# A change to a kernel

A Trainium2 kernel in raw Bass. Each change is traced through the code before it is run; then its result is given, and at the end why.

## The inputs

From the reference program:

~~~python
D_MODEL = 1024
BATCH = 1
SEQ = 1024
DEPTH = 1
MIX_WIDTH = D_MODEL
ATT_WIDTH = MIX_WIDTH // 2
SGU_WIDTH = MIX_WIDTH - ATT_WIDTH
DIFF_HEADS = 4
DIFF_HEAD_DIM = ATT_WIDTH // DIFF_HEADS // 2
DIFF_VALUE_DIM = 2 * DIFF_HEAD_DIM
ROPE_DIM = DIFF_HEAD_DIM // 4
ROPE_THETA = 500000.0
QBLOCK = 128
SGU_GROUPS = 4
SGU_GROUP_WIDTH = SGU_WIDTH // SGU_GROUPS
CHUNK = 128
Q_COLS = DIFF_HEADS * 2 * DIFF_HEAD_DIM
K_COLS = DIFF_HEADS * 2 * DIFF_HEAD_DIM
V_COLS = DIFF_HEADS * DIFF_VALUE_DIM
IN_COLS = Q_COLS + K_COLS + V_COLS + 2 * SGU_WIDTH
N_GROUPS = 4
EXPERTS_PER_GROUP = 8
N_EXPERTS = N_GROUPS * EXPERTS_PER_GROUP
TOP_K_IN_GROUP = 2
D_FF_EXPERT = D_MODEL // 2
RMS_EPS = 1e-6
NEG_INF = -1e30
kernel_name = "hymba_diffattn_sgu_hmoe_layer"
~~~

The reference program's inputs, by name, type and shape:

~~~text
x: float32 [1, 1024, 1024]
positions: int32 [1, 1024]
norm_mix_g: float32 [1, 1024]
w_in: float32 [1, 1024, 2560]
q_norm_g: float32 [1, 64]
k_norm_g: float32 [1, 64]
lambda_q1: float32 [1, 64]
lambda_k1: float32 [1, 64]
lambda_q2: float32 [1, 64]
lambda_k2: float32 [1, 64]
diff_out_norm_g: float32 [1, 128]
sgu_ln_g: float32 [1, 512]
sgu_ln_b: float32 [1, 512]
sgu_w: float32 [1, 4, 128, 128]
sgu_b: float32 [1, 4, 128]
sgu_out_norm_g: float32 [1, 4, 128]
w_out: float32 [1, 1024, 1024]
norm_ffn_g: float32 [1, 1024]
router_group_w: float32 [1, 1024, 4]
router_group_b: float32 [1, 4]
router_expert_w: float32 [1, 1024, 32]
router_expert_b: float32 [1, 32]
expert_w_gate: float32 [1, 32, 1024, 512]
expert_w_up: float32 [1, 32, 1024, 512]
expert_w_down: float32 [1, 32, 512, 1024]
~~~

## The kernel

This version passes the check below. Parts that the changes do not touch are left out, as marked.

~~~python
from contextlib import ExitStack
import numpy as np
import concourse.bass as bass
from concourse import mybir
ALU = mybir.AluOpType
ACT = mybir.ActivationFunctionType
AX = mybir.AxisListType
F32 = mybir.dt.float32
F32R = mybir.dt.float32r
BF16 = mybir.dt.bfloat16
I32 = mybir.dt.int32
P = 128
BANK = 512
KB = 1024
D = 1024
SEQ = 1024
T = SEQ // P
KD = D // P
H = 4
DH = 64
QK = 2 * H
ROPE = DH // 4
HALF = ROPE // 2
THETA = 500000.0
G = 4
WB = 512
NB_IN = 5
EPS = 1e-6
LAMBDA_INIT = 0.2
NEG = -1e30
NG, EG = 4, 8
NE = NG * EG
F = 512
OVER = 2 * SEQ // P - 1
NT = NE + OVER + 2
NTHR = SEQ // P - 1
ROUNDS = ((0, 2), (2, 6), (6, OVER))
EMPTY = 1 << 20
SV, SU, Q, K, V = range(5)
COLUMN = {Q: 0, K: 1, V: 2, SU: 3, SV: 4}
STEPS = NB_IN * KD
CHUNKS = 6
AHEAD = 5
CHUNK = 3 * D * F // CHUNKS // P
PROBS = 3
RAW, RING = 8, 4
def build(nc, x, positions, norm_mix_g, w_in, q_norm_g, k_norm_g, lambda_q1, lambda_k1, lambda_q2,
# ... lines 48 to 51 left out
    with ctx:
        hn2_dram = nc.dram_tensor("hn2_rows", [SEQ, D], F32).ap()
        y_dram = nc.dram_tensor("expert_rows", [2 * SEQ, D], F32).ap()
        base = -(-nc.sbuf_base // 64) * 64
        A = base + 31 * KB
        B = A + 64 * KB
        C = B + 80 * KB
        at_const = [base]
        def place(name, shape, dt, offset):
            return nc.alloc_sbuf_tensor_at(name, shape, dt, offset=offset)
        def const(name, shape, dt):
            size = int(np.prod(shape[1:])) * (2 if dt == BF16 else 4)
            t = place(name, shape, dt, at_const[0])
            at_const[0] += -(-size // 32) * 32
            assert at_const[0] <= A, name
            return t
# ... lines 68 to 104 left out
        sq = const("sq", [P, 2, WB], F32)
        rp = const("rp", [P, 4, QK, HALF], F32)
        nmax = const("nmax", [P, 2 * H * T], F32)
        lsum = const("lsum", [P, H * T, 2], F32)
        linv = const("linv", [P, H * T, 2], F32)
        mixc = const("mixc", [P, H * T], F32)
        hn_hi = place("hn_hi", [P, KD, SEQ], F32R, A)
        hn_lo = place("hn_lo", [P, KD, SEQ], F32R, A + 32 * KB)
        qT = place("qT", [P, H, SEQ], F32, A)
        kT = place("kT", [P, H, SEQ], F32, A + 16 * KB)
        att = place("att", [P, T, WB], F32, A + 32 * KB)
        h = place("h", [P, T, D], F32, A)
        hn2 = place("hn2", [P, 2, D], F32, B + 40 * KB)
        sq2 = place("sq2", [P, D], F32, at_gmix)
        hnT2 = place("hnT2", [P, KD, P], F32, at_ln)
        lg = place("lg", [P, T, NG + NE], F32, at_sq)
        actT_hi = place("actT_hi", [P, F // P, P], F32R, A + 36 * KB)
        actT_lo = place("actT_lo", [P, F // P, P], F32R, A + 52 * KB)
        q = place("q", [P, T, WB], F32, B)
        k = place("k", [P, T, WB], F32, B + 16 * KB)
        v = place("v", [P, T, WB], F32, B + 32 * KB)
        sv = place("sv", [P, T, WB], F32, B + 48 * KB)
        su = place("su", [P, T, WB], F32, B + 64 * KB)
        xin = place("xin", [P, T, D], F32, B + 40 * KB)
        xs = place("xs", [P, 2, D], F32, B + 16 * KB)
        sq1 = place("sq1", [P, D], F32, B + 24 * KB)
        wsm = place("wsm", [P, G, P], F32, B + 32 * KB)
        prob = place("prob", [P, PROBS, 2, SEQ], F32, B)
        probT = place("probT", [P, 2, T, P], F32, B + 48 * KB)
        mix_hi = place("mix_hi", [P, 2, KD, P], F32R, B)
        mix_lo = place("mix_lo", [P, 2, KD, P], F32R, B + 8 * KB)
        w_raw = place("w_raw", [P, RAW, WB], F32, C)
        w_hi = place("w_hi", [P, RING, WB], F32R, C + 16 * KB)
        w_lo = place("w_lo", [P, RING, WB], F32R, C + 24 * KB)
        wo_raw = place("wo_raw", [P, KD, D], F32, C)
        wo_lo = place("wo_lo", [P, KD, D], F32R, C)
        wo_hi = [place(f"wo_hi{kk}", [P, D], F32R, at + 4 * KB * (kk % n)) for kk, (at, n) in
                 enumerate(4 * [(A + 48 * KB, 4)] + 2 * [(B + 24 * KB, 2)] + 2 * [(B + 56 * KB, 2)])]
        ew_raw = place("ew_raw", [P, CHUNKS, CHUNK], F32, B)
        ew_lo = place("ew_lo", [P, CHUNKS, CHUNK], F32R, B)
        ew_hi = place("ew_hi", [P, CHUNKS, CHUNK], F32R, B + CHUNKS * CHUNK * 4)
        xg = place("xg", [P, D], F32, C + 16 * KB)
        xT_hi = place("xT_hi", [P, KD, P], F32R, C + 20 * KB)
        xT_lo = place("xT_lo", [P, KD, P], F32R, A + 48 * KB)
        y = place("y", [P, D], F32, C + 24 * KB)
        gact = place("gact", [P, F], F32, C + 28 * KB)
        hid = place("hid", [P, F], F32, C + 30 * KB)
        yin = place("yin", [P, T, 2, D], F32, B)
        R = A + 38 * KB
        at_r = [R]
        def scratch(name, shape, dt=F32):
            size = int(np.prod(shape[1:])) * (2 if dt == BF16 else 4)
            t = place(name, shape, dt, at_r[0])
            at_r[0] += -(-size // 32) * 32
            assert at_r[0] <= A + 48 * KB, name
            return t
        r8 = {n: scratch(n, [P, T]) for n in ("gmax", "gsum", "pgrp", "grank", "m1", "r1", "m2", "r2", "dm", "e2",
                                                "den", "gate1", "gate2")}
        gd = scratch("gd", [P, T, NG])
        grk = scratch("grk", [P, T, NG])
# ... lines 165 to 198 left out
        PS = [ctx.enter_context(nc.psum_tensor(f"ps{i}", [P, 2 * BANK], F32)) for i in range(4)]
        def bank(i):
            return PS[i // 2][:, BANK * (i % 2):BANK * (i % 2) + BANK]
        def q_bank(t):
            return bank(6 - 2 * (t % 2))
        def k_bank(t):
            return bank(7 - 2 * (t % 2))
        def sem(name):
            return ctx.enter_context(nc.semaphore(name))
# ... lines 208 to 222 left out
        qk_turned, qT_done, kT_done, sg_ready, sg_gated, sg_done = (
            sem(n) for n in ("qk_turned", "qT_done", "kT_done", "sg_ready", "sg_gated", "sg_done"))
        s_ready, max_done, exp_done, a_ready, a_turned, aT_done, o_ready, o_done = (
            sem(n) for n in ("s_ready", "max_done", "exp_done", "a_ready", "a_turned", "aT_done", "o_ready", "o_done"))
        att_done = sem("att_done")
        mix_turned, mix_hi_done, mix_lo_done = sem("mix_turned"), sem("mix_hi_done"), sem("mix_lo_done")
        wo_hi_done, wo_lo_done, mixed = sem("wo_hi_done"), sem("wo_lo_done"), sem("mixed")
        h_ready, ss2_ready, hn2_ready = sem("h_ready"), sem("ss2_ready"), sem("hn2_ready")
        hn2_out = [sem("hn2_out0"), sem("hn2_out1")]
# ... lines 232 to 249 left out
        def w_slice(s):
            c = w_cols[s // KD]
            return w_in[0, (s % KD) * P:(s % KD + 1) * P, c * WB:(c + 1) * WB]
        def expert_chunk(e, c):
            w = (expert_w_gate, expert_w_up, expert_w_down)[c // 2]
            rows = w.shape[2] // 2
            return w[0, bass.ds(e, 1), (c % 2) * rows:(c % 2 + 1) * rows, :].rearrange("o (k p) n -> p (o k) n", p=P)
        def by_row(ew, c):
            return ew[:, c, :].rearrange("p (k n) -> p k n", n=F if c < 4 else D)
        SMALL = [(lng[:, :], sgu_ln_g.broadcast_to([P, WB])), (lnb[:, :], sgu_ln_b.broadcast_to([P, WB])),
                 (gsgu[:, :], sgu_out_norm_g.rearrange("l g d -> l (g d)").broadcast_to([P, WB])),
# ... lines 261 to 272 left out
        def done_groups(u):
            return sum(-(-(w // H + 1) // 4) for w in range(u + 1))
        def more_tiles(engine, tile, first=0):
            for start, end in ROUNDS:
                e = engine.value_load(eidi[0:1, 0, start:start + 1], min_val=0, max_val=NE)
                with engine.If(e < NE):
                    with engine.Fori(first + start, first + end) as o:
                        e = engine.value_load(eidi[0:1, 0, bass.ds(o - first if first else o, 1)], min_val=0,
                                              max_val=NE)
                        with engine.If(e < NE):
                            tile(o)
        norm_at = {12: (su, 0), 13: (att, 0), 14: (su, 1), 16: (att, 1), 17: (su, 2), 18: (att, 2), 19: (su, 3),
                   20: (su, 4), 21: (att, 3), 22: (su, 5), 23: (su, 6), 24: (su, 7), 25: (att, 4), 27: (att, 5),
                   31: (att, 6), 32: (att, 7)}
        normed = list(norm_at.values())
        block = ctx.enter_context(nc.Block())
        @block.sync
# ... lines 290 to 317 left out
            def load_more(o):
                weights = sp.value_load(eidi[0:1, 1, bass.ds(o, 1)], min_val=0, max_val=NE - 1)
                for c in range(CHUNKS):
                    sp.wait_ge(chunk_used, CHUNKS * (NE - 1) + CHUNKS * o + c + 1)
                    sp.dma_start(by_row(ew_raw, c), expert_chunk(weights, c)).then_inc(ew_in[c], 16)
# ... lines 323 to 331 left out
        def _(pool):
            steps = [0]
            def link(ins):
                steps[0] += 1
                ins.then_inc(pool_step, 1)
                pool.wait_ge(pool_step, steps[0])
            pool.memset(onesb[:, :], 1.0).then_inc(made, 1)
# ... lines 339 to 351 left out
            def rstd(dst, src, n):
                link(pool.tensor_scalar(dst, src, 1.0 / n, EPS, ALU.mult, ALU.add))
                return pool.tensor_tensor(dst, dst, half[:, 0:dst.shape[1]], ALU.pow)
# ... lines 355 to 372 left out
            def rotate(n):
# ... lines 374 to 384 left out
                pool.wait_ge(pool_step, steps[0])
                pool.tensor_tensor(x1, rp[:, 0], rp[:, 1], ALU.subtract).then_inc(qk_done, 1)
                pool.tensor_tensor(x2, rp[:, 2], rp[:, 3], ALU.add).then_inc(qk_done, 1)
            pool.wait_ge(sin_done, 2)
# ... lines 389 to 395 left out
            rotate(2 * T - 1)
            for kk in range(KD):
                pool.wait_ge(wo_hi_done, kk + 1)
                pool.tensor_tensor(wo_lo[:, kk, :], wo_raw[:, kk, :], wo_hi[kk][:, :].bitcast(F32), ALU.subtract)\
                    .then_inc(wo_lo_done, 1)
            for i, (m, t) in enumerate(normed):
                mt = m[:, t, :].rearrange("p (g d) -> p g d", d=P)
# ... lines 403 to 407 left out
                if m is su:
                    pool.tensor_tensor(su[:, t, :], su[:, t, :], gsgu[:, :], ALU.mult).then_inc(sg_done, 1)
                else:
                    pool.tensor_tensor(mt, mt, gatt[:, :].unsqueeze(1).broadcast_to([P, H, P]), ALU.mult)\
                        .then_inc(att_done, 1)
# ... lines 413 to 428 left out
            for c in range(AHEAD):
                pool.wait_ge(ew_hi_done, c + 1)
                pool.tensor_tensor(ew_lo[:, c, :], ew_raw[:, c, :], ew_hi[:, c, :].bitcast(F32), ALU.subtract)\
                    .then_inc(ew_lo_done, 1)
            pool.wait_ge(slots_ready, 1)
            last_token, last_row = pool.to_reg(SEQ - 1), pool.to_reg(2 * SEQ - 1)
            def fetch_rows(i, is_set, times):
                pool.tensor_copy(idx1[:, :], slots[:, bass.ds(i, 1), 0]).then_inc(is_set, 1)
                for b in range(2):
                    pool.wait_ge(hn2_out[b], 16 * T // 2)
                pool.wait_ge(is_set, times)
                pool.indirect_dma_start(
                    out=xg[:, :], out_offset=None, in_=hn2_dram,
                    in_offset=bass.IndirectOffsetOnAxis(ap=idx1[:, 0:1], axis=0),
                    bounds_check=last_token, oob_is_err=False).then_inc(rows_in, 16)
# ... lines 444 to 468 left out
        def _(act):
            def copy(dst, src):
                return nc.scalar.activation(dst, src, ACT.Copy)
            def square_x(t):
                act.wait_ge(x_in[t], 16)
                if t:
                    act.wait_ge(ss_ready, t)
                nc.scalar.activation(sq1[:, :], xin[:, t, :], ACT.Square,
                                     accum_out=ss[:, t:t + 1]).then_inc(ss_ready, 1)
            def split_w(s):
                act.wait_ge(w_in_sem[s % RAW], 16 * (s // RAW + 1))
                if s >= RING:
                    act.wait_ge(w_used, s - RING + 1)
                copy(w_hi[:, s % RING, :], w_raw[:, s % RAW, :]).then_inc(w_hi_done, 1)
            for t in range(3):
                square_x(t)
            for t in range(T):
                if t + 3 < T:
                    square_x(t + 3)
                act.wait_ge(x_turned, t + 1)
                copy(hn_hi[:, :, P * t:P * t + P], PS[t % 2][:, :].rearrange("p (k n) -> p k n", n=P))\
                    .then_inc(hn_hi_done, 1)
            for s in range(RING):
# ... lines 492 to 497 left out
            def evacuate(j):
                for t in range(T):
                    if t < T - 1:
                        act.wait_ge(acc_ready, (T - 1) * j + t + 1)
                    else:
                        act.wait_ge(w_used, KD * (j + 1))
                    dst = {SV: sv, SU: su, Q: q, K: k, V: v}[j]
                    nc.scalar.activation(dst[:, t, :], bank(t), ACT.Gelu if j in (SV, SU) else ACT.Copy)\
                        .then_inc(acc_out, 1)
            for s in range(STEPS):
# ... lines 508 to 510 left out
                    split_w(s + RING)
            for t in range(T):
                act.wait_ge(qk_turned, 2 * t + 1)
                copy(qT[:, :, P * t:P * t + P], q_bank(t).rearrange("p (h n) -> p h n", n=P)).then_inc(qT_done, 1)
            def exponentials(u, m):
                n = u // H + 1
                act.wait_ge(max_done, 2 * u + m + 1)
                if u >= PROBS:
                    act.wait_ge(a_turned, done_groups(u - PROBS))
                nc.scalar.activation(prob[:, u % PROBS, m, 0:P * n], PS[(2 * u + m) % 3][:, 0:P * n], ACT.Exp,
                                     bias=nmax[:, 2 * u + m:2 * u + m + 1],
                                     accum_out=lsum[:, u, m:m + 1]).then_inc(exp_done, 1)
            def turned_out(u, group):
                w = min(4, u // H + 1 - 4 * group)
                act.wait_ge(a_turned, done_groups(u - 1) + group + 1)
                if u >= 2:
                    act.wait_ge(o_ready, u - 1)
                copy(probT[:, u % 2, 4 * group:4 * group + w, :],
                     bank(6)[:, 0:P * w].rearrange("p (k n) -> p k n", n=P)).then_inc(aT_done, 1)
            def sum_squares(i):
                m, t = normed[i]
                if m is su:
                    act.wait_ge(sg_gated, 2 * G if t >= T // 2 else G)
                else:
                    act.wait_ge(o_done, H * (t + 1))
                act.wait_ge(inv_done, max(2 * T, 2 * T + i - 1))
                for g in range(H):
                    nc.scalar.activation(sq[:, i % 2, P * g:P * g + P], m[:, t, P * g:P * g + P], ACT.Square,
                                         accum_out=sums[:, i % 2, g:g + 1]).then_inc(sums_done, 1)
            act.wait_ge(wo_in, 16)
            exponentials(0, 0)
            exponentials(0, 1)
            for u in range(H * T):
                if u + 1 < H * T:
                    exponentials(u + 1, 0)
                turned_out(u, 0)
                if u + 1 < H * T:
                    exponentials(u + 1, 1)
                if u >= H * T // 2:
                    turned_out(u, 1)
                if u < KD:
                    copy(wo_hi[u][:, :], wo_raw[:, u, :]).then_inc(wo_hi_done, 1)
                if u in norm_at:
                    sum_squares(list(norm_at).index(u))
            sum_squares(2 * T - 1)
            def upper_mixed(t):
                act.wait_ge(mix_turned, t + 1)
                copy(mix_hi[:, t % 2, :, :], PS[0][:, :].rearrange("p (k n) -> p k n", n=P))\
                    .then_inc(mix_hi_done, 1)
            def second_norm(t):
                act.wait_ge(h_ready, 2 * t + 2)
                if t:
                    act.wait_ge(ss2_ready, t)
                nc.scalar.activation(sq2[:, :], h[:, t, :], ACT.Square,
                                     accum_out=ss2[:, t:t + 1]).then_inc(ss2_ready, 1)
            def norm_out(t):
                act.wait_ge(hn2_ready, t + 1)
                act.dma_start(hn2_dram[P * t:P * t + P, :], hn2[:, t % 2, :]).then_inc(hn2_out[t % 2], 16)
                act.wait_ge(h_turned, t + 1)
                if t:
                    act.wait_ge(logits, t)
                copy(hnT2[:, :, :], PS[1][:, :].rearrange("p (k n) -> p k n", n=P)).then_inc(hT_done, 1)
            upper_mixed(0)
            for t in range(T + 1):
                if t:
                    second_norm(t - 1)
                if t + 1 < T:
                    upper_mixed(t + 1)
                if t:
                    norm_out(t - 1)
            def split_chunks(i, chunks):
                for c in chunks:
                    act.wait_ge(ew_in[c], 16 * i + 16)
                    copy(ew_hi[:, c, :], ew_raw[:, c, :]).then_inc(ew_hi_done, 1)
            def turn_rows(i):
                act.wait_ge(rows_turned, i + 1)
                copy(xT_hi[:, :, :], PS[1][:, :].rearrange("p (k n) -> p k n", n=P)).then_inc(xT_hi_done, 1)
            def tile(i, ahead):
                act.wait_ge(chunk_used, CHUNKS * i + 2)
                nc.scalar.activation(gact[:, :], bank(0), ACT.Silu).then_inc(silu_done, 1)
                split_chunks(i, range(AHEAD, CHUNKS))
                act.wait_ge(hid_turned, i + 1)
                copy(actT_hi[:, :, :], bank(4).rearrange("p (k n) -> p k n", n=P)).then_inc(actT_hi_done, 1)
                turn_rows(i + 1)
                if ahead:
                    split_chunks(i + 1, range(AHEAD - 1))
                act.wait_ge(chunk_used, CHUNKS * i + CHUNKS)
                act.wait_ge(idx2_set, i + 1)
                copy(y[:, 0:BANK], bank(6)).then_inc(ya_done, 1)
                if ahead:
                    split_chunks(i + 1, range(AHEAD - 1, AHEAD))
            act.wait_ge(mixed, 2 * T)
# ... lines 603 to 612 left out
            def one_more(o):
                split_chunks(o + NE, range(AHEAD))
                tile(o + NE, False)
            more_tiles(act, one_more)
        @block.vector
        def _(dve):
            steps = [0]
            def link(ins):
                steps[0] += 1
                ins.then_inc(dve_step, 1)
                dve.wait_ge(dve_step, steps[0])
            def residual(t, b):
                if b == 0:
                    dve.wait_ge(hx_in[t], 16)
                dve.wait_ge(mixed, 2 * t + b + 1)
                dst = h[:, t, BANK * b:BANK * b + BANK]
                dve.tensor_tensor(dst, bank(4 + b), dst, ALU.add).then_inc(h_ready, 1)
            def take_logits(t):
                dve.wait_ge(logits, t + 1)
                dve.tensor_tensor(lg[:, t, :], bank(6 + t % 2)[:, 0:NG + NE], rbias[:, :], ALU.add).then_inc(lg_done, 1)
            dve.wait_ge(gmix_in, 16)
            def scale_x(t):
                dve.wait_ge(rs_ready, t + 1)
                if t >= 2:
                    dve.wait_ge(x_turned, t - 1)
                dve.scalar_tensor_tensor(out=xs[:, t % 2, :], in0=xin[:, t, :], scalar=rs[:, t:t + 1],
                                         in1=gmix[:, :], op0=ALU.mult, op1=ALU.mult).then_inc(xs_ready, 1)
            def lower(dst, turned, hi, t):
                return dve.tensor_tensor(dst[:, :, P * t:P * t + P],
                                         turned.rearrange("p (k n) -> p k n", n=P),
                                         hi[:, :, P * t:P * t + P].bitcast(F32), ALU.subtract)
            scale_x(0)
            for t in range(T):
                if t + 1 < T:
                    scale_x(t + 1)
                dve.wait_ge(hn_hi_done, t + 1)
                lower(hn_lo, PS[t % 2][:, :], hn_hi, t).then_inc(hn_lo_done, 1)
            def split_w(s):
                dve.wait_ge(w_hi_done, s + 1)
                dve.tensor_tensor(w_lo[:, s % RING, :], w_raw[:, s % RAW, :], w_hi[:, s % RING, :].bitcast(F32),
                                  ALU.subtract).then_inc(w_lo_done, 1)
            for s in range(RING):
                split_w(s)
# ... lines 656 to 661 left out
            ROUND = 1.5 * 2.0 ** 23
# ... lines 663 to 665 left out
            link(dve.tensor_scalar(turns, turns, ROUND, None, ALU.add))
            link(dve.tensor_scalar(turns, turns, ROUND, None, ALU.subtract))
            for c in (T1, T2, float(np.float32(T3))):
                link(dve.scalar_tensor_tensor(out=a0, in0=turns, scalar=-c, in1=a0, op0=ALU.mult, op1=ALU.add))
            LIM = 3.1415925
# ... lines 671 to 677 left out
            dve.wait_ge(lam_exp, 1)
            link(dve.tensor_tensor(lam[:, 4:5], lam[:, 3:4], lam[:, 2:3], ALU.subtract))
            link(dve.tensor_scalar(lam[:, 5:6], lam[:, 4:5], -LAMBDA_INIT, None, ALU.add))
            dve.wait_ge(ws_turned, 1)
            dve.tensor_copy(wsT[:, :, :], bank(7).rearrange("p (g n) -> p g n", n=P)).then_inc(ws_out, 1)
            def layer_norm(t):
                dve.wait_ge(acc_out, T * SV + t + 1)
                if t:
                    dve.wait_ge(mv_ready, t)
                link(dve.bn_stats(stat[:, :], sv[:, t, :]))
                dve.bn_aggr(mv[:, t, :], stat[:, :]).then_inc(mv_ready, 1)
            def item(n):
                return (q, k)[n // T][:, n % T, :].rearrange("p (g d) -> p g d", d=DH)
            def norm_sums(n):
                dve.wait_ge(acc_out, T * Q + n + 1)
                if n >= 2:
                    dve.wait_ge(inv_done, n - 1)
                if n:
                    dve.wait_ge(sums_done, n)
                link(dve.tensor_tensor(sq[:, 0, :], item(n), item(n), ALU.mult))
                dve.reduce_sum(sums[:, n % 2, :], sq[:, 0, :].rearrange("p (g d) -> p g d", d=DH), AX.X)\
                    .then_inc(sums_done, 1)
            def scale(n):
                dve.wait_ge(inv_done, n + 1)
                link(dve.tensor_tensor(item(n), item(n), inv[:, n % 2, :].unsqueeze(2).broadcast_to([P, QK, DH]),
                                       ALU.mult))
                dve.tensor_tensor(item(n), item(n), (gq, gk)[n // T][:, :].unsqueeze(1).broadcast_to([P, QK, DH]),
                                  ALU.mult).then_inc(scaled, 1)
# ... lines 706 to 719 left out
                c0, g = T // 2 * (i // G), i % G
                dve.wait_ge(sg_ready, i + 1)
                dst = su[:, c0:c0 + T // 2, P * g:P * g + P]
                dve.scalar_tensor_tensor(out=dst, in0=bank(i % 6).rearrange("p (c d) -> p c d", d=P),
                                         scalar=bs[:, g:g + 1], in1=dst, op0=ALU.add, op1=ALU.mult)\
                    .then_inc(sg_gated, 1)
            for t in range(T):
                dve.wait_ge(qk_turned, 2 * t + 2)
                dve.tensor_copy(kT[:, :, P * t:P * t + P], k_bank(t).rearrange("p (h n) -> p h n", n=P))\
                    .then_inc(kT_done, 1)
            def maximum(u, m):
                n = u // H + 1
                dve.wait_ge(s_ready, 2 * u + m + 1)
                dve.tensor_reduce(nmax[:, 2 * u + m:2 * u + m + 1], PS[(2 * u + m) % 3][:, 0:P * n], AX.X, ALU.max,
                                  negate=True).then_inc(max_done, 1)
            def combine(u):
                n = u // H + 1
                dve.wait_ge(exp_done, 2 * u + 2)
                link(dve.reciprocal(linv[:, u, :], lsum[:, u, :]))
                link(dve.scalar_tensor_tensor(out=mixc[:, u:u + 1], in0=lsum[:, u, 0:1], scalar=lam[:, 5:6],
                                              in1=linv[:, u, 1:2], op0=ALU.mult, op1=ALU.mult))
                dve.scalar_tensor_tensor(out=prob[:, u % PROBS, 0, 0:P * n], in0=prob[:, u % PROBS, 1, 0:P * n],
                                         scalar=mixc[:, u:u + 1], in1=prob[:, u % PROBS, 0, 0:P * n],
                                         op0=ALU.mult, op1=ALU.add).then_inc(a_ready, 1)
            def head_out(u):
                t, hd = u // H, u % H
                dve.wait_ge(o_ready, u + 1)
                dve.tensor_scalar(att[:, t, P * hd:P * hd + P], bank(7)[:, 0:P], linv[:, u, 0:1], None, ALU.mult)\
                    .then_inc(o_done, 1)
            maximum(0, 0)
            maximum(0, 1)
            maximum(1, 0)
            for u in range(H * T):
                if u + 1 < H * T:
                    maximum(u + 1, 1)
                combine(u)
                if u + 2 < H * T:
                    maximum(u + 2, 0)
                if u >= 2:
                    head_out(u - 2)
            head_out(H * T - 2)
            head_out(H * T - 1)
            def lower_mixed(t):
                dve.wait_ge(mix_hi_done, t + 1)
                dve.tensor_tensor(mix_lo[:, t % 2, :, :], PS[0][:, :].rearrange("p (k n) -> p k n", n=P),
                                  mix_hi[:, t % 2, :, :].bitcast(F32), ALU.subtract).then_inc(mix_lo_done, 1)
            def second_norm(t):
                dve.wait_ge(rs2_ready, t + 1)
                if t >= 2:
                    dve.wait_ge(hn2_out[t % 2], 16 * (t // 2))
                    dve.wait_ge(h_turned, t - 1)
                dve.scalar_tensor_tensor(out=hn2[:, t % 2, :], in0=h[:, t, :], scalar=rs2[:, t:t + 1],
                                         in1=gffn[:, :], op0=ALU.mult, op1=ALU.mult).then_inc(hn2_ready, 1)
            lower_mixed(0)
            for t in range(T + 1):
                if t:
                    residual(t - 1, 1)
                if t + 1 < T:
                    lower_mixed(t + 1)
                if t:
                    second_norm(t - 1)
                if t < T:
                    residual(t, 0)
                if t >= 2:
                    take_logits(t - 2)
            take_logits(T - 1)
            dve.wait_ge(lg_done, T)
            dve.wait_ge(rtab, 5)
            R8 = {n: m[:, :] for n, m in r8.items()}
            def over(m, shape):
                return m.unsqueeze(2).broadcast_to(shape)
            gs, es = [P, T, NG], [P, T, NE]
            link(dve.tensor_reduce(R8["gmax"], lg[:, :, 0:NG], AX.X, ALU.max))
            dve.tensor_tensor(gd[:, :, :], lg[:, :, 0:NG], over(R8["gmax"], gs), ALU.subtract).then_inc(gd_ready, 1)
            dve.wait_ge(gd_ready, 1)
            link(dve.scalar_tensor_tensor(out=grk[:, :, :], in0=gd[:, :, :], scalar=0.0,
                                          in1=revg[:, :].unsqueeze(1).broadcast_to(gs),
                                          op0=ALU.is_equal, op1=ALU.mult))
            link(dve.tensor_reduce(R8["grank"], grk[:, :, :], AX.X, ALU.max))
            link(dve.tensor_tensor(pen[:, :, :], grk[:, :, :], over(R8["grank"], gs), ALU.is_equal))
            link(dve.tensor_scalar(pen[:, :, :], pen[:, :, :], -1.0, -NEG, ALU.add, ALU.mult))
            link(dve.tensor_tensor(ev[:, :, :].rearrange("p t (g e) -> p t g e", e=EG),
                                   lg[:, :, NG:].rearrange("p t (g e) -> p t g e", e=EG),
# ... lines 803 to 812 left out
            dve.tensor_tensor(cnt[:, :, :], oh1[:, :, :], oh2[:, :, :], ALU.add).then_inc(cnt_ready, 1)
            dve.tensor_tensor(R8["dm"], R8["m2"], R8["m1"], ALU.subtract).then_inc(dm_ready, 1)
            dve.wait_ge(counted, 1)
            link(dve.tensor_copy(total[:, :], bank(7)[:, 0:NE]))
# ... lines 817 to 826 left out
            all_over = before
            link(dve.tensor_tensor(offs[:, :], all_over, nover[:, :], ALU.subtract))
            link(dve.tensor_tensor(offs[:, :], offs[:, :], ecol, ALU.subtract))
            link(dve.tensor_scalar(offs[:, :], offs[:, :], float(NE - 1), float(P), ALU.add, ALU.mult))
            pos = bank(6)[:, 0:T * NE].rearrange("p (t e) -> p t e", e=NE)
# ... lines 832 to 877 left out
            def split_chunks(i, chunks):
                for c in chunks:
                    dve.wait_ge(ew_hi_done, CHUNKS * i + c + 1)
                    dve.tensor_tensor(ew_lo[:, c, :], ew_raw[:, c, :], ew_hi[:, c, :].bitcast(F32), ALU.subtract)\
                        .then_inc(ew_lo_done, 1)
            def turn_rows(i):
                dve.wait_ge(xT_hi_done, i + 1)
                dve.tensor_tensor(xT_lo[:, :, :], PS[1][:, :].rearrange("p (k n) -> p k n", n=P),
                                  xT_hi[:, :, :].bitcast(F32), ALU.subtract).then_inc(xT_lo_done, 1)
            def tile(i, ahead):
                split_chunks(i, range(AHEAD, CHUNKS))
# ... lines 889 to 892 left out
                dve.tensor_tensor(actT_lo[:, :, :], bank(4).rearrange("p (k n) -> p k n", n=P),
                                  actT_hi[:, :, :].bitcast(F32), ALU.subtract).then_inc(actT_lo_done, 1)
                turn_rows(i + 1)
                if ahead:
# ... lines 897 to 906 left out
            def one_more(o):
                split_chunks(o + NE, range(AHEAD))
                tile(o + NE, False)
# ... lines 910 to 918 left out
        def _(pe):
            pe.wait_ge(made, 5)
            def turn(dst, src, n=KD):
                for b in range(n):
                    ins = pe.transpose(dst[:, P * b:P * b + P], src[:, P * b:P * b + P], ident[:, :])
                return ins
            for t in range(T):
                pe.wait_ge(xs_ready, t + 1)
                if t >= 2:
                    pe.wait_ge(hn_lo_done, t - 1)
                turn(PS[t % 2][:, :], xs[:, t % 2, :]).then_inc(x_turned, 1)
            pe.wait_ge(ws_masked, 1)
            for g in range(G):
                ins = pe.transpose(bank(7)[:, P * g:P * g + P], wsm[:, g, :], ident[:, :])
            ins.then_inc(ws_turned, 1)
            pe.wait_ge(hn_lo_done, T)
            def project(s, hi, lo):
                j, kk = s // KD, s % KD
                pe.wait_ge(w_lo_done, s + 1)
                for t in range(T):
                    if kk == 0 and j:
                        pe.wait_ge(acc_out, T * (j - 1) + t + 1)
                    if s == 0 and t == 7:
                        pe.wait_ge(ws_out, 1)
                    rows = slice(P * t, P * t + P)
                    w = w_hi[:, s % RING, :]
                    pe.matmul(bank(t), lo[:, kk, rows], w, start=(kk == 0), stop=False)
                    pe.matmul(bank(t), hi[:, kk, rows], w_lo[:, s % RING, :], start=False, stop=False)
                    ins = pe.matmul(bank(t), hi[:, kk, rows], w, start=False, stop=(kk == KD - 1))
                    if kk == KD - 1 and t < T - 1:
                        ins.then_inc(acc_ready, 1)
                ins.then_inc(w_used, 1)
            for s in range(STEPS):
                project(s, hn_hi, hn_lo)
            pe.wait_ge(sv_done, T)
            for i in range(2 * G):
                c0, g = T // 2 * (i // G), i % G
                if i < 6:
                    pe.wait_ge(acc_out, T * (NB_IN - 1) + i + 1)
                else:
                    pe.wait_ge(sg_gated, i - 5)
                pe.matmul(bank(i % 6).rearrange("p (c d) -> p c d", d=P), wsT[:, g, :],
# ... lines 961 to 973 left out
            pe.wait_ge(sg_gated, 2 * G)
            def scores(u, m):
                t, hd, w = u // H, u % H, 2 * u + m
                n = P * (t + 1)
                if w >= 3:
                    pe.wait_ge(exp_done, w - 2)
                half = slice(DH * m, DH * m + DH)
                for c0 in range(0, n, BANK):
                    c1 = min(n, c0 + BANK)
                    pe.matmul(PS[w % 3][:, c0:c1], qT[half, hd, P * t:P * t + P], kT[half, hd, c0:c1],
                              start=True, stop=(c1 < n))
                pe.matmul(PS[w % 3][:, n - P:n], identb[:, :], causal[:, :], start=False, stop=True)\
                    .then_inc(s_ready, 1)
            def turn_weights(u, group):
                pe.wait_ge(a_ready, u + 1)
                before = done_groups(u - 1) + group
                if before:
                    pe.wait_ge(aT_done, before)
                turn(bank(6), prob[:, u % PROBS, 0, BANK * group:], min(4, u // H + 1 - 4 * group))\
                    .then_inc(a_turned, 1)
            def values(u):
                n, hd = u // H + 1, u % H
                if u:
                    pe.wait_ge(o_done, u)
                pe.wait_ge(aT_done, done_groups(u))
                for b in range(n):
                    ins = pe.matmul(bank(7)[:, 0:P], probT[:, u % 2, b, :], v[:, b, P * hd:P * hd + P],
                                    start=(b == 0), stop=(b == n - 1))
                ins.then_inc(o_ready, 1)
            for u in range(2):
                for m in range(2):
                    scores(u, m)
            for u in range(H * T):
                for group in range(2):
                    if u + 2 < H * T:
                        scores(u + 2, group)
                    if group <= u // H // 4:
                        turn_weights(u, group)
                if u:
                    values(u - 1)
            values(H * T - 1)
            def product(dst, hi, lo, w_hi, w_lo, first, last):
                pe.matmul(dst, hi, w_hi, start=first, stop=False)
                pe.matmul(dst, hi, w_lo, start=False, stop=False)
                return pe.matmul(dst, lo, w_hi, start=False, stop=last)
            def turn_mixed(t):
                pe.wait_ge(att_done, t + 1)
                pe.wait_ge(sg_done, t + 1)
                if t:
                    pe.wait_ge(mix_lo_done, t)
                turn(PS[0][:, 0:BANK], att[:, t, :], H)
                turn(PS[0][:, BANK:], su[:, t, :], G).then_inc(mix_turned, 1)
            def project_out(t, b):
                pe.wait_ge(mix_lo_done, t + 1)
                if t:
                    pe.wait_ge(h_ready, 2 * t - 1 + b)
                cols = slice(BANK * b, BANK * b + BANK)
                for kk in range(KD):
                    ins = product(bank(4 + b), mix_hi[:, t % 2, kk, :], mix_lo[:, t % 2, kk, :], wo_hi[kk][:, cols],
                                  wo_lo[:, kk, cols], kk == 0, kk == KD - 1)
                ins.then_inc(mixed, 1)
            def turn_normed(t):
                pe.wait_ge(hn2_ready, t + 1)
                if t:
                    pe.wait_ge(hT_done, t)
                turn(PS[1][:, :], hn2[:, t % 2, :]).then_inc(h_turned, 1)
            def router_logits(t):
                pe.wait_ge(hT_done, t + 1)
                if t >= 2:
                    pe.wait_ge(lg_done, t - 1)
                for b in range(KD):
                    ins = pe.matmul(bank(6 + t % 2)[:, 0:NG + NE], hnT2[:, b, :], router[:, b, :],
                                    start=(b == 0), stop=(b == KD - 1))
                ins.then_inc(logits, 1)
            pe.wait_ge(exp_done, 2 * H * T)
            pe.wait_ge(o_done, H * T)
            pe.wait_ge(wo_lo_done, KD)
            turn_mixed(0)
            for t in range(T + 1):
                if t + 1 < T:
                    turn_mixed(t + 1)
                if t < T:
                    project_out(t, 0)
                if t:
                    turn_normed(t - 1)
                if t < T:
                    project_out(t, 1)
                if t:
                    router_logits(t - 1)
            pe.wait_ge(cnt_ready, 1)
            flat = cnt[:, :, :].rearrange("p t e -> p (t e)")
            pe.matmul(bank(6)[:, 0:T * NE], earlier[:, :], flat, start=True, stop=False)
            for t in range(T):
                if t + 1 < T:
                    later = [P, T - 1 - t, NE]
                    pe.matmul(bank(6)[:, NE * (t + 1):NE * T].rearrange("p (t e) -> p t e", e=NE), onesb[:, :],
                              cnt[:, t:t + 1, :].broadcast_to(later), start=False, stop=(t == T - 2))
                ins = pe.matmul(bank(7)[:, 0:NE], onesb[:, :], cnt[:, t, :], start=(t == 0), stop=(t == T - 1))
            ins.then_inc(counted, 1)
            pe.wait_ge(hot_ready, 3)
            for ct in range(2 * T):
                ins = pe.matmul(bank(5)[:, 0:2 * NT], hot_row[:, ct, :],
                                entries[:, ct, :, :].rearrange("p v n -> p (v n)"), start=(ct == 0),
                                stop=(ct == 2 * T - 1))
            ins.then_inc(table_ready, 1)
            def turn_rows(i, part):
                if part == 0:
                    pe.wait_ge(rows_in, 16 * i + 16)
                cols = slice(BANK * part, BANK * part + BANK)
                ins = turn(PS[1][:, cols], xg[:, cols], KD // 2)
                if part:
                    ins.then_inc(rows_turned, 1)
            def tile(i):
                pe.wait_ge(xT_lo_done, i + 1)
                for side in range(2):
                    for kk in range(KD):
                        c, row = 2 * side + kk // (KD // 2), kk % (KD // 2)
                        if row == 0:
                            pe.wait_ge(ew_lo_done, CHUNKS * i + c + 1)
                        ins = product(bank(side), xT_hi[:, kk, :], xT_lo[:, kk, :], by_row(ew_hi, c)[:, row, :],
                                      by_row(ew_lo, c)[:, row, :], kk == 0, kk == KD - 1)
                        if row == KD // 2 - 1:
                            ins.then_inc(chunk_used, 1)
                turn_rows(i + 1, 0)
                pe.wait_ge(hid_done, i + 1)
                turn(bank(4), hid[:, :], F // P).then_inc(hid_turned, 1)
                turn_rows(i + 1, 1)
                pe.wait_ge(actT_hi_done, i + 1)
                for kk in range(F // P):
                    c, row = 4 + kk // 2, kk % 2
                    if row == 0:
                        pe.wait_ge(ew_lo_done, CHUNKS * i + c + 1)
                    for b in range(2):
                        cols = slice(BANK * b, BANK * b + BANK)
                        for w in (ew_hi, ew_lo):
                            pe.matmul(bank(6 + b), actT_hi[:, kk, :], by_row(w, c)[:, row, cols],
                                      start=(kk == 0 and w is ew_hi), stop=False)
                pe.wait_ge(actT_lo_done, i + 1)
                for kk in range(F // P):
                    for b in range(2):
                        ins = pe.matmul(bank(6 + b), actT_lo[:, kk, :],
                                        by_row(ew_hi, 4 + kk // 2)[:, kk % 2, BANK * b:BANK * b + BANK],
                                        start=False, stop=(kk == F // P - 1))
                    if kk % 2:
                        ins.then_inc(chunk_used, 1)
            pe.wait_ge(lg_done, T)
            pe.wait_ge(slots_ready, 1)
# ... lines 1121 to 1126 left out
_INS = ["x", "positions", "norm_mix_g", "w_in", "q_norm_g", "k_norm_g", "lambda_q1", "lambda_k1", "lambda_q2",
# ... lines 1128 to 1130 left out
def kernel(**inputs):
# ... lines 1132 to 1137 left out
    for name in _INS:
        a = _np.ascontiguousarray(inputs[name])
        arrays[f"in_{name}"] = a
        args.append(nc.dram_tensor(f"in_{name}", a.shape, _mybir.dt.from_np(a.dtype), kind="ExternalInput").ap())
    args.append(nc.dram_tensor("out_0", (1, SEQ, D), F32, kind="ExternalOutput").ap())
# ... lines 1143 to 1146 left out
~~~

## The check

Each version is built for the chip and then run in the instruction-level simulator with its race detector on. The run must end, and the outputs must be finite and agree with the reference within bounds. A version can fail by a data race, a semaphore race, a deadlock, NaN or inf, wrong values, a read of memory that it has not written, or a refusal by the build. The simulator fills memory that was never written with NaN and refuses most reads of bytes that still belong to an earlier tile.

## Change 1, to the kernel above

~~~diff
--- before.py
+++ after.py
@@ -537,12 +537,18 @@
                 for g in range(H):
                     nc.scalar.activation(sq[:, i % 2, P * g:P * g + P], m[:, t, P * g:P * g + P], ACT.Square,
                                          accum_out=sums[:, i % 2, g:g + 1]).then_inc(sums_done, 1)
+            def upper_mixed(t):
+                act.wait_ge(mix_turned, t + 1)
+                copy(mix_hi[:, t % 2, :, :], PS[0][:, :].rearrange("p (k n) -> p k n", n=P))\
+                    .then_inc(mix_hi_done, 1)
             act.wait_ge(wo_in, 16)
             exponentials(0, 0)
             exponentials(0, 1)
             for u in range(H * T):
                 if u + 1 < H * T:
                     exponentials(u + 1, 0)
+                else:
+                    upper_mixed(0)
                 turned_out(u, 0)
                 if u + 1 < H * T:
                     exponentials(u + 1, 1)
@@ -553,10 +559,6 @@
                 if u in norm_at:
                     sum_squares(list(norm_at).index(u))
             sum_squares(2 * T - 1)
-            def upper_mixed(t):
-                act.wait_ge(mix_turned, t + 1)
-                copy(mix_hi[:, t % 2, :, :], PS[0][:, :].rearrange("p (k n) -> p k n", n=P))\
-                    .then_inc(mix_hi_done, 1)
             def second_norm(t):
                 act.wait_ge(h_ready, 2 * t + 2)
                 if t:
@@ -570,7 +572,6 @@
                 if t:
                     act.wait_ge(logits, t)
                 copy(hnT2[:, :, :], PS[1][:, :].rearrange("p (k n) -> p k n", n=P)).then_inc(hT_done, 1)
-            upper_mixed(0)
             for t in range(T + 1):
                 if t:
                     second_norm(t - 1)
@@ -746,6 +747,10 @@
                 dve.wait_ge(o_ready, u + 1)
                 dve.tensor_scalar(att[:, t, P * hd:P * hd + P], bank(7)[:, 0:P], linv[:, u, 0:1], None, ALU.mult)\
                     .then_inc(o_done, 1)
+            def lower_mixed(t):
+                dve.wait_ge(mix_hi_done, t + 1)
+                dve.tensor_tensor(mix_lo[:, t % 2, :, :], PS[0][:, :].rearrange("p (k n) -> p k n", n=P),
+                                  mix_hi[:, t % 2, :, :].bitcast(F32), ALU.subtract).then_inc(mix_lo_done, 1)
             maximum(0, 0)
             maximum(0, 1)
             maximum(1, 0)
@@ -755,14 +760,12 @@
                 combine(u)
                 if u + 2 < H * T:
                     maximum(u + 2, 0)
+                if u == H * T - 1:
+                    lower_mixed(0)
                 if u >= 2:
                     head_out(u - 2)
             head_out(H * T - 2)
             head_out(H * T - 1)
-            def lower_mixed(t):
-                dve.wait_ge(mix_hi_done, t + 1)
-                dve.tensor_tensor(mix_lo[:, t % 2, :, :], PS[0][:, :].rearrange("p (k n) -> p k n", n=P),
-                                  mix_hi[:, t % 2, :, :].bitcast(F32), ALU.subtract).then_inc(mix_lo_done, 1)
             def second_norm(t):
                 dve.wait_ge(rs2_ready, t + 1)
                 if t >= 2:
@@ -770,7 +773,6 @@
                     dve.wait_ge(h_turned, t - 1)
                 dve.scalar_tensor_tensor(out=hn2[:, t % 2, :], in0=h[:, t, :], scalar=rs2[:, t:t + 1],
                                          in1=gffn[:, :], op0=ALU.mult, op1=ALU.mult).then_inc(hn2_ready, 1)
-            lower_mixed(0)
             for t in range(T + 1):
                 if t:
                     residual(t - 1, 1)
@@ -1000,10 +1002,33 @@
                     ins = pe.matmul(bank(7)[:, 0:P], probT[:, u % 2, b, :], v[:, b, P * hd:P * hd + P],
                                     start=(b == 0), stop=(b == n - 1))
                 ins.then_inc(o_ready, 1)
+            def product(dst, hi, lo, w_hi, w_lo, first, last):
+                pe.matmul(dst, hi, w_hi, start=first, stop=False)
+                pe.matmul(dst, hi, w_lo, start=False, stop=False)
+                return pe.matmul(dst, lo, w_hi, start=False, stop=last)
+            def turn_mixed(t):
+                pe.wait_ge(att_done, t + 1)
+                pe.wait_ge(sg_done, t + 1)
+                if t:
+                    pe.wait_ge(mix_lo_done, t)
+                turn(PS[0][:, 0:BANK], att[:, t, :], H)
+                turn(PS[0][:, BANK:], su[:, t, :], G).then_inc(mix_turned, 1)
+            def project_out(t, b):
+                pe.wait_ge(mix_lo_done, t + 1)
+                if t:
+                    pe.wait_ge(h_ready, 2 * t - 1 + b)
+                cols = slice(BANK * b, BANK * b + BANK)
+                for kk in range(KD):
+                    ins = product(bank(4 + b), mix_hi[:, t % 2, kk, :], mix_lo[:, t % 2, kk, :], wo_hi[kk][:, cols],
+                                  wo_lo[:, kk, cols], kk == 0, kk == KD - 1)
+                ins.then_inc(mixed, 1)
             for u in range(2):
                 for m in range(2):
                     scores(u, m)
             for u in range(H * T):
+                if u == H * T - 1:
+                    pe.wait_ge(exp_done, 2 * H * T)
+                    turn_mixed(0)
                 for group in range(2):
                     if u + 2 < H * T:
                         scores(u + 2, group)
@@ -1011,27 +1036,9 @@
                         turn_weights(u, group)
                 if u:
                     values(u - 1)
+            pe.wait_ge(wo_lo_done, KD)
+            project_out(0, 0)
             values(H * T - 1)
-            def product(dst, hi, lo, w_hi, w_lo, first, last):
-                pe.matmul(dst, hi, w_hi, start=first, stop=False)
-                pe.matmul(dst, hi, w_lo, start=False, stop=False)
-                return pe.matmul(dst, lo, w_hi, start=False, stop=last)
-            def turn_mixed(t):
-                pe.wait_ge(att_done, t + 1)
-                pe.wait_ge(sg_done, t + 1)
-                if t:
-                    pe.wait_ge(mix_lo_done, t)
-                turn(PS[0][:, 0:BANK], att[:, t, :], H)
-                turn(PS[0][:, BANK:], su[:, t, :], G).then_inc(mix_turned, 1)
-            def project_out(t, b):
-                pe.wait_ge(mix_lo_done, t + 1)
-                if t:
-                    pe.wait_ge(h_ready, 2 * t - 1 + b)
-                cols = slice(BANK * b, BANK * b + BANK)
-                for kk in range(KD):
-                    ins = product(bank(4 + b), mix_hi[:, t % 2, kk, :], mix_lo[:, t % 2, kk, :], wo_hi[kk][:, cols],
-                                  wo_lo[:, kk, cols], kk == 0, kk == KD - 1)
-                ins.then_inc(mixed, 1)
             def turn_normed(t):
                 pe.wait_ge(hn2_ready, t + 1)
                 if t:
@@ -1039,20 +1046,18 @@
                 turn(PS[1][:, :], hn2[:, t % 2, :]).then_inc(h_turned, 1)
             def router_logits(t):
                 pe.wait_ge(hT_done, t + 1)
+                if t == 0:
+                    pe.wait_ge(o_done, H * T)
                 if t >= 2:
                     pe.wait_ge(lg_done, t - 1)
                 for b in range(KD):
                     ins = pe.matmul(bank(6 + t % 2)[:, 0:NG + NE], hnT2[:, b, :], router[:, b, :],
                                     start=(b == 0), stop=(b == KD - 1))
                 ins.then_inc(logits, 1)
-            pe.wait_ge(exp_done, 2 * H * T)
-            pe.wait_ge(o_done, H * T)
-            pe.wait_ge(wo_lo_done, KD)
-            turn_mixed(0)
             for t in range(T + 1):
                 if t + 1 < T:
                     turn_mixed(t + 1)
-                if t < T:
+                if 0 < t < T:
                     project_out(t, 0)
                 if t:
                     turn_normed(t - 1)
~~~

### Trace

1. The diff, hunk by hunk.
   - ACT: `upper_mixed` is defined earlier. `upper_mixed(0)` moves into the `else:` branch at u=31, before `turned_out(31, 0)`. It reads PS[0] (banks 0-1), writes `mix_hi[:, 0]`, waits on `mix_turned` and increments `mix_hi_done`.
   - ACT: the old definition and the old call after `sum_squares(2 * T - 1)` go.
   - DVE: `lower_mixed` is defined earlier. `lower_mixed(0)` moves to u=31, after `combine(31)` and before `head_out(29)`. It reads PS[0] and `mix_hi[:, 0]`, writes `mix_lo[:, 0]` and increments `mix_lo_done`. The old call after `head_out(31)` goes.
   - PE: `product`, `turn_mixed` and `project_out` are defined earlier. At u=31, `wait_ge(exp_done, 64)` and `turn_mixed(0)` come before `turn_weights(31, ...)`.
   - PE: `wait_ge(wo_lo_done, KD)` and `project_out(0, 0)` (bank 4) come before `values(31)`.
   - PE: `router_logits(0)` gains `wait_ge(o_done, 32)`. The three waits and the call before the final loop go, and the loop runs `project_out(t, 0)` only for 0 < t < T.

2. Do the new waits form a cycle?
   - PE at u=31 needs `exp_done` 64. The last two are `exponentials(31, 0)` and `exponentials(31, 1)`, both issued by ACT at u=30.
   - Between them ACT runs `turned_out(30, 0)`, which waits for a_turned of group 0 of u=30 (PE u=30, already issued) and `o_ready` 29 (`values(28)`, PE u=29).
   - Scores (31,0) and (31,1) were issued at PE u=29. Their maxima are at DVE u=29 and u=30.
   - `turn_mixed(0)` also needs `att_done` 1 and `sg_done` 1. These follow from `norm_at` entries 13 (`att`, 0) and 12 (`su`, 0), handled by Pool in that order.
   - All of these precede u=31, so the wait is met.

3. What follows that wait?
   - ACT `upper_mixed(0)` needs `mix_turned` 1, which PE gives before `turn_weights(31, 0)`.
   - DVE `lower_mixed(0)` needs `mix_hi_done` 1. By then `combine(31)` has already been issued, so PE gets `a_ready` 32.
   - `values(30)` needs `o_done` 30, from `head_out(29)` after `lower_mixed(0)`. `project_out(0, 0)` needs `mix_lo_done` 1 and `wo_lo_done` 8, the latter coming from u<8. `values(31)` needs `o_done` 31, from `head_out(30)`.
   - No cycle appears.

4. Is PS[0] free for `turn_mixed(0)`?
   - Scores use `PS[w % 3]`. The last user of PS[0] is w=63, and w=62 uses PS[2] (banks 4-5).
   - Each `exponentials` waits for its `max_done`, so `exp_done` 64 covers both the ACT and the DVE readers.
   - The same count frees bank 4 for `project_out(0, 0)`. `turn_weights` uses bank 6 and `values` bank 7, so banks 0, 1 and 4 are disjoint from those.

5. Which SBUF bytes do the moved writes hit?
   - `prob` is at B with shape [P, 3, 2, 1024] in F32, so each slot is 2*1024*4 = 8 KiB: slot 0 at B to B+8K, slot 1 at B+8K to B+16K, slot 2 at B+16K to B+24K. Within a slot, m=0 takes the first 4 KiB.
   - `mix_hi` is at B. Its half 0 is 8*128*4 = 4 KiB: B to B+4K.
   - `mix_lo` is at B+8K. Its half 0 is B+8K to B+12K.
   - Late heads: 29%3=2, 30%3=0, 31%3=1.
   - So `mix_hi[:, 0]` covers `prob[:, 0, 0]`, the weights of u=30, and `mix_lo[:, 0]` covers `prob[:, 1, 0]`, the weights of u=31, byte for byte.

6. Does `upper_mixed(0)` overwrite the weights of u=30 too early?
   - Their readers are `turn_weights(30, 0)` and `(30, 1)`, both on PE at u=30, before `turn_mixed(0)`.
   - The Trainium skill's TensorEngine page states that matmuls start and complete in program order. `mix_turned` is attached to a later transpose, so its arrival means those reads are over.
   - The write by `combine(30)` precedes them through `a_ready`. This overlap is ordered.

7. Does `lower_mixed(0)` overwrite the weights of u=31 too early?
   - Writer of the weights: `combine(31)` writes `prob[:, 1, 0, 0:1024]` and increments `a_ready` to 32.
   - Readers: `turn_weights(31, 0)` reads columns 0-511 after `pe.wait_ge(a_ready, u + 1)`. `turn_weights(31, 1)` reads columns 512-1023 after also waiting for `aT_done` = `done_groups(30) + 1`, which ACT gives in `turned_out(31, 0)`.
   - Next DVE instruction after `combine(31)`: `if u + 2 < H * T` is false at 31, so `lower_mixed(0)` comes at once with a single wait, `dve.wait_ge(mix_hi_done, t + 1)`, that is 1.

8. Does `mix_hi_done` 1 imply that PE has read those weights?
   - It is given by ACT after `mix_turned` 1, which belongs to `turn_mixed(0)`. In PE order that stands before both `turn_weights(31, ...)`.
   - Neither `a_turned` nor `aT_done` nor `o_ready` 32 is waited on by DVE before the write to `mix_lo[:, 0]`.
   - In the old code, `lower_mixed(0)` stood after `head_out(31)`, whose `o_ready` 32 comes from `values(31)`, after both groups were turned and copied. That ordering left with the move.
   - So a DVE write to B+8K..B+12K and PE reads of the same bytes have no order between them.

9. How do the two fall in time?
   - PE group 1 must wait for ACT to run `turned_out(31, 0)`, which ACT issues after `upper_mixed(0)`. `mix_hi_done`, by contrast, releases DVE as soon as `upper_mixed(0)` ends.
   - DVE can therefore be writing `mix_lo` while group 0 is being transposed, and before group 1 is. Wrong attention weights for head 31 would follow too, but the unordered pair is met first and holds on every schedule.

10. Remaining places.
   - `hn2` at B+40K overlaps `v` rows 4-7, but DVE `second_norm(0)` still follows `head_out(31)`, which needs `o_ready` 32.
   - `router_logits(0)` in bank 6 and `router_logits(1)` in bank 7 follow the new `o_done` 32 wait.
   - `mix_hi[:, 1]` is written after `mix_turned` 2, later than every turn of weights.
   - The loads that feed `hx_in` are in left-out lines, and nothing is claimed about them.

11. Weighing: steps 2 and 3 show no deadlock and steps 4 and 6 show ordered banks and bytes. The fault is in steps 7 and 8: `lower_mixed(0)` on DVE writes the bytes of `prob[:, 1, 0]` while PE `turn_weights(31, 0)` and `(31, 1)` still have to read them, with no semaphore between. The race detector is expected to report this pair before any output is compared.

Verdict before the run: it fails with a data race (chance of passing: 3 in 100).

### Result

The version failed with a data race.

~~~text
RaceCondition: Single-core race (core 0)
WRITE(mix_lo_113) without proper synchronization with prior op READ(prob_110) which is PE instruction #1533, but this WRITE is only synchronized with PE instructions through #1532.
Prior Instruction I-5793 :  PE Matmult wait:S[aT_done]>=46 out=[dt.float32@ps3_set:[[1024, 128], [1, 128]]] in=[dt.float32@ident_49_set:[[128, 128], [1, 128]], dt.float32@prob_110_set+2048:[[6144, 128], [1, 128]]] start_tensor_calc=True stop_tensor_calc=True is_transpose=True tile_size=(128, 128) tile_position=(0, 0) 
Current Instruction I-3354 : DVE TensorTensor wait:S[mix_hi_done]>=1 out=[dt.float32r@mix_lo_113_set:[[2048, 128], [1, 1024]]] in=[dt.float32@ps0_set:[[1024, 128], [1, 1024]], dt.float32@mix_hi_112_set:[[2048, 128], [1, 1024]]] op=AluOpType.subtract  update:S[mix_lo_done]++1
~~~

## Trying a fix

Steps 7 and 8 found it. WRITE(mix_lo_113) is `lower_mixed(0)`, waiting only for `mix_hi_done` 1; READ(prob_110), PE #1533 with `aT_done` 46 at offset 2048, is `turn_weights(31, 0)`. DVE needs `a_turned` 48, `done_groups(31)`, which also covers group 1.

~~~diff
--- before.py
+++ after.py
@@ -762,4 +762,5 @@
                     maximum(u + 2, 0)
                 if u == H * T - 1:
+                    dve.wait_ge(a_turned, done_groups(u))
                     lower_mixed(0)
                 if u >= 2:
~~~

The 48th `a_turned` comes with the last transpose of `turn_weights(31, 1)`, so both reads precede the write. That transpose needs `a_ready` 32, already given by `combine(31)`, and `aT_done` 47 from `turned_out(31, 0)`, which needs only `o_ready` 30. `head_out(29)` is held longer, but `values(30)` comes after that transpose on PE anyway, so no cycle forms. A second race hidden behind the first, perhaps in left-out lines, is the remaining risk. Chance of passing: 90 in 100.

The patched version passed the check.

The run confirms that waiting for `a_turned` 48 removes the race and forms no cycle; the patched version was not run on a chip. The patch cures the fault. It gives up the overlap of `lower_mixed(0)` with the turning of u=31's weights. Calling it after `head_out(30)` would also do: `o_ready` 31 follows `turn_weights(31, 1)`. "needs only `o_ready` 30" is false: `turned_out(31, 0)` also waits for `a_turned` 47.

## Why change 1 failed

The deciding rule comes from the code and the message: a write over bytes that another engine still has to read needs a semaphore that follows the last of those reads, and no semaphore orders this pair. The passing kernel ran `lower_mixed(0)` after `head_out(31)`, whose `o_ready` 32 follows `values(31)`.

The Trainium skill's architecture page calls unsynchronised access by independent engines a real hazard, so a chip could transpose overwritten weights (not run).

The trace in hindsight. The forecast before the first run was right. Steps 5, 7 and 8 decided it, and they hold. One harmless detail is off: step 2 has Pool handle entries 13 (`att`, 0) and 12 (`su`, 0) "in that order", while `normed` holds (`su`, 0) first; PE waits for both counts, so nothing depends on it. Step 9's damage to group 1 is timing that no run shows. Step 10 leaves the `hx_in` loads open because their lines are left out; the patched version passed, so nothing there trips the check. No run showed a second fault.

To carry over. When a write into a buffer placed over a rotating ring is moved earlier, work out which ring slot its bytes cover, and check that the wait before it follows the last reader of those bytes, not merely some earlier instruction on the reader's engine.
